# Tick spacing of the background generators for block compression and paired-head attention in the even layer

A Trainium2 kernel in Tile, reviewed for correctness before it was run.

## The reference

~~~python
import math
import jax, jax.numpy as jnp
from jax import lax
import numpy as np
D_MODEL = 2048
BATCH = 1
SEQ = 256
DEPTH = 2
N_EVEN = (DEPTH + 1) // 2
N_ODD = DEPTH // 2
NORM_EPS = 1e-6
NEG_INF = -1e30
FORCE_SCORE = 1e30
TINY = 1e-30
D_A = D_MODEL
A_DK = 128
A_HEADS = D_A // 128
A_DV = D_A // A_HEADS
A_QK = A_HEADS * A_DK
A_CHUNK = 64
D_B = D_MODEL
B_HEADS = 16
B_DH = D_B // B_HEADS
B_KV = 4
B_HPG = B_HEADS // B_KV
B_KVW = B_KV * B_DH
CMP_LEN = 32
CMP_STRIDE = 16
SEL_LEN = 64
SEL_TOPK = 16
WIN = 512
WIN_QB = 128
SEL_QB = 32
D_RNN = 2560
RG_BLOCKS = 10
RG_BS = D_RNN // RG_BLOCKS
CONV_W = 4
RG_C = 8.0
EVEN_SIZES = (A_QK, A_QK, D_A, D_A, D_B, B_KVW, B_KVW, B_KVW, B_KVW, B_KVW, B_KVW, 3 * B_HEADS, D_B)
EVEN_IN = sum(EVEN_SIZES)
EVEN_SPLIT_AT = tuple(int(v) for v in np.cumsum(EVEN_SIZES)[:-1])
EVEN_MIX = D_A + D_B
kernel_name = "hybrid_hgrn2_nsa_rglru_trunk"
def rms_norm(x, w):
    xf = x.astype(jnp.float32)
    y = xf * lax.rsqrt(jnp.mean(xf * xf, axis=-1, keepdims=True) + NORM_EPS)
    return (y * w.astype(jnp.float32)).astype(x.dtype)
def alibi_slopes(n):
    return jnp.asarray(2.0 ** (-8.0 * np.arange(1, n + 1) / n), dtype=jnp.float32)
def hgrn2(q, fz, v, lb, gain):
    bsz, T, _ = q.shape
    f32 = jnp.float32
    qf = jax.nn.silu(q.astype(f32))
    fz = fz.astype(f32)
    f = lb + (1.0 - lb) * jax.nn.sigmoid(fz)
    logf = jnp.log(jnp.maximum(f, TINY))
    k = (1.0 - lb) * jax.nn.sigmoid(-fz)
    vf = v.astype(f32)
    nc = T // A_CHUNK
    def to_chunks(a, d):
        return a.reshape(bsz, nc, A_CHUNK, A_HEADS, d).transpose(1, 0, 3, 2, 4)
    qc, kc, gc, vc = to_chunks(qf, A_DK), to_chunks(k, A_DK), to_chunks(logf, A_DK), to_chunks(vf, A_DV)
    causal = jnp.tril(jnp.ones((A_CHUNK, A_CHUNK), dtype=bool))[None, None, :, :, None]
    def step(S, inp):
        qt, kt, gt, vt = inp
        b = jnp.cumsum(gt, axis=2)
        o_inter = jnp.einsum('bhtk,bhkv->bhtv', qt * jnp.exp(b), S)
        rel = b[:, :, :, None, :] - b[:, :, None, :, :]
        decay = jnp.exp(jnp.where(causal, rel, NEG_INF))
        att = jnp.einsum('bhtk,bhsk,bhtsk->bhts', qt, kt, decay)
        o = o_inter + jnp.einsum('bhts,bhsv->bhtv', att, vt)
        b_last = b[:, :, -1:, :]
        S = jnp.exp(b_last[:, :, 0, :])[..., None] * S + jnp.einsum('bhsk,bhsv->bhkv', kt * jnp.exp(b_last - b), vt)
        return S, o
    S0 = jnp.zeros((bsz, A_HEADS, A_DK, A_DV), f32)
    _, o = lax.scan(step, S0, (qc, kc, gc, vc))
    o = o.transpose(1, 0, 3, 2, 4).reshape(bsz, T, A_HEADS, A_DV)
    o = o * lax.rsqrt(jnp.mean(o * o, axis=-1, keepdims=True) + NORM_EPS)
    return (o.reshape(bsz, T, D_A) * gain.astype(f32)).astype(q.dtype)
def nsa(q, kc, vc, ks, vs, kw, vw, gate_logits, pe_k, w1_k, w2_k, pe_v, w1_v, w2_v):
    bsz, T, _ = q.shape
    f32 = jnp.float32
    dt = q.dtype
    scale = B_DH ** -0.5
    slopes = alibi_slopes(B_HEADS).reshape(B_KV, B_HPG)
    def heads(a, n):
        return a.reshape(bsz, T, n, B_DH).transpose(0, 2, 1, 3)
    qh = heads(q, B_HEADS).reshape(bsz, B_KV, B_HPG, T, B_DH)
    pos = np.arange(T)
    n_cmp = (T - CMP_LEN) // CMP_STRIDE + 1
    cmp_idx = np.arange(n_cmp)[:, None] * CMP_STRIDE + np.arange(CMP_LEN)[None, :]
    def compress(a, pe, w1, w2):
        blk = heads(a, B_KV)[:, :, cmp_idx] + pe
        hid = jax.nn.silu(blk.reshape(bsz, B_KV, n_cmp, CMP_LEN * B_DH) @ w1)
        return hid @ w2
    Kc = compress(kc, pe_k, w1_k, w2_k)
    Vc = compress(vc, pe_v, w1_v, w2_v)
    dist_c = pos[:, None] - cmp_idx[None, :, -1]
    mask_c = dist_c >= 0
    s = jnp.einsum('bghtd,bgnd->bghtn', qh, Kc).astype(f32) * scale - slopes[..., None, None] * dist_c.astype(np.float32)
    p_cmp = jnp.where(mask_c, jax.nn.softmax(jnp.where(mask_c, s, NEG_INF), axis=-1), 0.0)
    o_cmp = jnp.einsum('bghtn,bgnd->bghtd', p_cmp.astype(dt), Vc)
    n_slc = T // SEL_LEN
    c_start = np.arange(n_cmp) * CMP_STRIDE
    s_start = np.arange(n_slc) * SEL_LEN
    overlap = ((c_start[:, None] <= s_start[None, :] + SEL_LEN - 1) &
               (c_start[:, None] + CMP_LEN - 1 >= s_start[None, :])).astype(np.float32)
    imp = jnp.einsum('bghtn,nj->bgtj', p_cmp, overlap)
    blk = np.arange(n_slc)[None, :]
    cur = (pos // SEL_LEN)[:, None]
    valid = blk <= cur
    forced = (blk == 0) | (blk == cur) | (blk == cur - 1)
    score = jnp.where(forced, FORCE_SCORE, jnp.where(valid, imp, NEG_INF))
    topk = min(SEL_TOPK, n_slc)
    _, idx = lax.top_k(score, topk)
    Ks = heads(ks, B_KV).reshape(bsz, B_KV, n_slc, SEL_LEN, B_DH)
    Vs = heads(vs, B_KV).reshape(bsz, B_KV, n_slc, SEL_LEN, B_DH)
    nqb = T // SEL_QB
    q_blocks = qh.reshape(bsz, B_KV, B_HPG, nqb, SEL_QB, B_DH).transpose(3, 0, 1, 2, 4, 5)
    idx_blocks = idx.reshape(bsz, B_KV, nqb, SEL_QB, topk).transpose(2, 0, 1, 3, 4)
    t_blocks = jnp.arange(T).reshape(nqb, SEL_QB)
    bi = jnp.arange(bsz)[:, None, None, None]
    gi = jnp.arange(B_KV)[None, :, None, None]
    offs = jnp.arange(SEL_LEN)
    def sel_block(args):
        qb, ib, tb = args
        kg = Ks[bi, gi, ib].reshape(bsz, B_KV, SEL_QB, topk * SEL_LEN, B_DH)
        vg = Vs[bi, gi, ib].reshape(bsz, B_KV, SEL_QB, topk * SEL_LEN, B_DH)
        kpos = (ib[..., None] * SEL_LEN + offs).reshape(bsz, B_KV, SEL_QB, topk * SEL_LEN)
        d = (tb[None, None, :, None] - kpos)[:, :, None]
        sb = jnp.einsum('bghqd,bgqsd->bghqs', qb, kg).astype(f32) * scale - slopes[:, :, None, None] * d.astype(f32)
        pb = jax.nn.softmax(jnp.where(d >= 0, sb, NEG_INF), axis=-1).astype(dt)
        return jnp.einsum('bghqs,bgqsd->bghqd', pb, vg)
    o_sel = lax.map(sel_block, (q_blocks, idx_blocks, t_blocks))
    o_sel = o_sel.transpose(1, 2, 3, 0, 4, 5).reshape(bsz, B_KV, B_HPG, T, B_DH)
    n_wb = T // WIN_QB
    span = WIN + WIN_QB
    kpos_w = np.arange(n_wb)[:, None] * WIN_QB - WIN + np.arange(span)[None, :]
    kidx = np.clip(kpos_w, 0, T - 1)
    Kw = heads(kw, B_KV)[:, :, kidx]
    Vw = heads(vw, B_KV)[:, :, kidx]
    qw = qh.reshape(bsz, B_KV, B_HPG, n_wb, WIN_QB, B_DH)
    d_w = pos.reshape(n_wb, WIN_QB)[:, :, None] - kpos_w[:, None, :]
    mask_w = (d_w >= 0) & (d_w < WIN) & (kpos_w[:, None, :] >= 0)
    sw = jnp.einsum('bghnqd,bgnkd->bghnqk', qw, Kw).astype(f32) * scale - slopes[:, :, None, None, None] * d_w.astype(np.float32)
    pw = jax.nn.softmax(jnp.where(mask_w, sw, NEG_INF), axis=-1).astype(dt)
    o_win = jnp.einsum('bghnqk,bgnkd->bghnqd', pw, Vw).reshape(bsz, B_KV, B_HPG, T, B_DH)
    g = jax.nn.sigmoid(gate_logits.astype(f32)).reshape(bsz, T, B_KV, B_HPG, 3).transpose(0, 2, 3, 1, 4)
    o = (g[..., 0:1] * o_cmp.astype(f32) + g[..., 1:2] * o_sel.astype(f32) + g[..., 2:3] * o_win.astype(f32))
    return o.transpose(0, 3, 1, 2, 4).reshape(bsz, T, D_B).astype(dt)
def rglru(xb, conv_w, conv_b, w_a, b_a, w_i, b_i, lam):
    bsz, T, _ = xb.shape
    f32 = jnp.float32
    xp = jnp.pad(xb, ((0, 0), (CONV_W - 1, 0), (0, 0)))
    xc = sum(xp[:, j:j + T] * conv_w[j] for j in range(CONV_W)) + conv_b
    xg = xc.reshape(bsz, T, RG_BLOCKS, RG_BS)
    r = jax.nn.sigmoid(jnp.einsum('btnd,nde->btne', xg, w_a).reshape(bsz, T, D_RNN).astype(f32) + b_a.astype(f32))
    i = jax.nn.sigmoid(jnp.einsum('btnd,nde->btne', xg, w_i).reshape(bsz, T, D_RNN).astype(f32) + b_i.astype(f32))
    log_a = -RG_C * jax.nn.softplus(-lam.astype(f32)) * r
    a = jnp.exp(log_a)
    u = jnp.sqrt(jnp.maximum(-jnp.expm1(2.0 * log_a), 0.0)) * (i * xc.astype(f32))
    def combine(c1, c2):
        a1, b1 = c1
        a2, b2 = c2
        return a1 * a2, a2 * b1 + b2
    _, h = lax.associative_scan(combine, (a, u), axis=1)
    return h.astype(xb.dtype)
def setup_inputs(seed: int = 0) -> dict:
    key = jax.random.key(seed)
    ks = jax.random.split(key, 24)
    nrm = jax.random.normal
    f32 = jnp.float32
    lo, hi = 0.9 ** (1.0 / RG_C), 0.999 ** (1.0 / RG_C)
    u = jax.random.uniform(ks[21], (N_ODD, D_RNN), f32, minval=lo, maxval=hi)
    return {
        'x': nrm(ks[0], (BATCH, SEQ, D_MODEL), f32),
        'norm_w': 1.0 + 0.02 * nrm(ks[1], (DEPTH, D_MODEL), f32),
        'final_norm_w': 1.0 + 0.02 * nrm(ks[2], (D_MODEL,), f32),
        'even_w_in': nrm(ks[3], (N_EVEN, D_MODEL, EVEN_IN), f32) * D_MODEL ** -0.5,
        'even_w_out': nrm(ks[4], (N_EVEN, EVEN_MIX, D_MODEL), f32) * EVEN_MIX ** -0.5,
        'hgrn_lb_logits': 0.5 * nrm(ks[5], (N_EVEN, A_QK), f32),
        'hgrn_norm_w': 1.0 + 0.02 * nrm(ks[6], (N_EVEN, D_A), f32),
        'cmp_pe_k': 0.02 * nrm(ks[7], (N_EVEN, CMP_LEN, B_DH), f32),
        'cmp_w1_k': nrm(ks[8], (N_EVEN, CMP_LEN * B_DH, B_DH), f32) * (CMP_LEN * B_DH) ** -0.5,
        'cmp_w2_k': nrm(ks[9], (N_EVEN, B_DH, B_DH), f32) * B_DH ** -0.5,
        'cmp_pe_v': 0.02 * nrm(ks[10], (N_EVEN, CMP_LEN, B_DH), f32),
        'cmp_w1_v': nrm(ks[11], (N_EVEN, CMP_LEN * B_DH, B_DH), f32) * (CMP_LEN * B_DH) ** -0.5,
        'cmp_w2_v': nrm(ks[12], (N_EVEN, B_DH, B_DH), f32) * B_DH ** -0.5,
        'odd_w_in': nrm(ks[13], (N_ODD, D_MODEL, 2 * D_RNN), f32) * D_MODEL ** -0.5,
        'odd_w_out': nrm(ks[14], (N_ODD, D_RNN, D_MODEL), f32) * D_RNN ** -0.5,
        'rg_conv_w': nrm(ks[15], (N_ODD, CONV_W, D_RNN), f32) * CONV_W ** -0.5,
        'rg_conv_b': 0.01 * nrm(ks[16], (N_ODD, D_RNN), f32),
        'rg_w_a': nrm(ks[17], (N_ODD, RG_BLOCKS, RG_BS, RG_BS), f32) * RG_BS ** -0.5,
        'rg_b_a': 0.01 * nrm(ks[18], (N_ODD, D_RNN), f32),
        'rg_w_i': nrm(ks[19], (N_ODD, RG_BLOCKS, RG_BS, RG_BS), f32) * RG_BS ** -0.5,
        'rg_b_i': 0.01 * nrm(ks[20], (N_ODD, D_RNN), f32),
        'rg_lambda': jnp.log(u) - jnp.log1p(-u),
    }
def reference(x, norm_w, final_norm_w, even_w_in, even_w_out, hgrn_lb_logits, hgrn_norm_w,
              cmp_pe_k, cmp_w1_k, cmp_w2_k, cmp_pe_v, cmp_w1_v, cmp_w2_v,
              odd_w_in, odd_w_out, rg_conv_w, rg_conv_b, rg_w_a, rg_b_a, rg_w_i, rg_b_i, rg_lambda):
    lb_sm = jax.nn.softmax(hgrn_lb_logits.astype(jnp.float32), axis=0)
    lb_all = jnp.cumsum(lb_sm, axis=0) - lb_sm[0]
    for layer in range(DEPTH):
        h = rms_norm(x, norm_w[layer])
        if layer % 2 == 0:
            e = layer // 2
            (a_q, a_f, a_i, a_g, b_q, b_kc, b_vc, b_ks, b_vs, b_kw, b_vw, b_gate, b_g) = jnp.split(
                h @ even_w_in[e], EVEN_SPLIT_AT, axis=-1)
            ya = hgrn2(a_q, a_f, a_i, lb_all[e], hgrn_norm_w[e]) * jax.nn.silu(a_g)
            yb = nsa(b_q, b_kc, b_vc, b_ks, b_vs, b_kw, b_vw, b_gate,
                     cmp_pe_k[e], cmp_w1_k[e], cmp_w2_k[e], cmp_pe_v[e], cmp_w1_v[e], cmp_w2_v[e]) * jax.nn.silu(b_g)
            y = jnp.concatenate([ya, yb], axis=-1) @ even_w_out[e]
        else:
            o = layer // 2
            xb, g = jnp.split(h @ odd_w_in[o], [D_RNN], axis=-1)
            hr = rglru(xb, rg_conv_w[o], rg_conv_b[o], rg_w_a[o], rg_b_a[o], rg_w_i[o], rg_b_i[o], rg_lambda[o])
            y = (hr * jax.nn.silu(g)) @ odd_w_out[o]
        x = x + y.astype(x.dtype)
    return rms_norm(x, final_norm_w)
_first_inputs = setup_inputs
def setup_inputs(seed=0):
    import zlib
    import numpy as np
    out = dict(_first_inputs(seed))
    spreads = {}
    factors = {'norm_w': 3.636,
     'final_norm_w': 7.632,
     'hgrn_norm_w': 19.197,
     'cmp_pe_k': 8.0,
     'cmp_w1_k': 3.317,
     'cmp_w2_k': 3.271,
     'cmp_pe_v': 39.002,
     'rg_conv_b': 10.017,
     'rg_b_a': 64.0,
     'rg_b_i': 64.0}
    for name, (base, spread) in spreads.items():
        noise = np.random.default_rng([zlib.crc32(name.encode()), seed]).standard_normal(out[name].shape)
        drawn = base * np.exp(spread * noise) if base else spread * noise
        out[name] = __import__('jax').numpy.asarray(drawn.astype(out[name].dtype))
    for name, factor in factors.items():
        out[name] = (out[name] * factor).astype(out[name].dtype)
    return out
_narrow_inputs = setup_inputs
def setup_inputs(seed=0):
    out = dict(_narrow_inputs(seed))
    wider = {'final_norm_w': 3.1,
     'hgrn_norm_w': 3.13,
     'cmp_pe_k': 5.22,
     'cmp_pe_v': 3.43,
     'rg_b_a': 3.76}
    for name, times in wider.items():
        mean = out[name].mean()
        out[name] = (mean + times * (out[name] - mean)).astype(out[name].dtype)
    return out
_drawn_inputs = setup_inputs
def setup_inputs(seed=0):
    import zlib
    import numpy as np
    out = dict(_drawn_inputs(seed))
    spreads = {}
    factors = {}
    for name, (base, spread) in spreads.items():
        noise = np.random.default_rng([zlib.crc32(name.encode()), seed]).standard_normal(out[name].shape)
        drawn = base * np.exp(spread * noise) if base else spread * noise
        out[name] = __import__('jax').numpy.asarray(drawn.astype(out[name].dtype))
    for name, factor in factors.items():
        out[name] = (out[name] * factor).astype(out[name].dtype)
    return out
~~~

## The kernel before

This version passed the check below.

Parts that the change does not touch are left out, as marked.

~~~python
from contextlib import ExitStack
import numpy as np
import concourse.bass as bass
import concourse.tile as tile
from concourse import mybir
from concourse._compat import with_exitstack
F32 = mybir.dt.float32
F32R = mybir.dt.float32r
U8 = mybir.dt.uint8
AF = mybir.ActivationFunctionType
ALU = mybir.AluOpType
AX = mybir.AxisListType
PSUM = bass.MemoryType.PSUM
P = 128
T = 256
D = 2048
KT = D // P
UC = 256
KC = 4
WP = KC * UC + 16
EPS = 1e-6
NEG = -1e30
TINY = 1e-30
HEADS = 16
SLOPES = [2.0 ** (-8.0 * (i + 1) / HEADS) for i in range(HEADS)]
SCALE = 128 ** -0.5
RNT = 20
AHEAD = 600
V_NW0, V_NW1, V_FW, V_LB, V_GAIN = 0, 16, 32, 48, 64
V_CW, V_CB, V_BA, V_BI, V_LAM = 80, 160, 180, 200, 220
V_PEK, V_PEV = 240, 272
NV = 304
C_ID, C_D0, C_D1, C_ROW, C_HEAD, C_I32, C_BLK, NCONST = 0, 128, 400, 928, 929, 931, 963, 967
def shape_constants():
# ... lines 35 to 37 left out
    def follows(w, d):
        n, u = 4 if d else 2, i[:32]
        t = u[(u // w) % n >= max(d, 1)]
        s = (i % 32)[:, None]
# ... lines 42 to 63 left out
def trunk_kernel(ctx: ExitStack, tc: tile.TileContext, x, vecs, consts, blocks, w_in, w_vg, w_out,
                 w1, w2, o_in, o_gate, o_out, out):
    nc = tc.nc
    V, S, TE = nc.vector, nc.scalar, nc.tensor
    ctx.enter_context(tc.manual_schedule(engines={mybir.EngineType.PE}))
    cst = ctx.enter_context(tc.tile_pool(name="cst", bufs=1))
    raw = ctx.enter_context(tc.tile_pool(name="raw", bufs=4))
    spl = ctx.enter_context(tc.tile_pool(name="spl", bufs=3))
    acc = ctx.enter_context(tc.tile_pool(name="acc", bufs=2, space=PSUM))
    sd = ctx.enter_context(tc.tile_pool(name="sd", bufs=4, space=PSUM))
    def bank():
        return sd.tile([P, 512], F32, name="sb")
    hx = cst.tile([P, KT, 2, T], F32R, name="hx")
    vec = cst.tile([P, NV], F32, name="vec")
    con = cst.tile([P, NCONST], F32, name="con")
    w2_sb = cst.tile([P, 2, P], F32, name="w2_sb")
    rB = cst.tile([P, T], F32, name="rB")
    rT = cst.tile([P, 2], F32, name="rT")
    ssum = cst.tile([P, 2, T], F32, name="ssum")
    ones = cst.tile([P, P], F32, name="ones")
    eps = cst.tile([P, 1], F32, name="eps")
# ... lines 85 to 114 left out
    def chunk(src, cols=KC * UC, pool=spl):
        r = raw.tile([P, KC * UC], F32, name="wr")
        nc.sync.dma_start(r[:, :cols] if len(src.shape) == 2 else
                          r[:, :cols].rearrange("p (k c) -> p k c", k=src.shape[1]), src)
        w = pool.tile([P, 2, WP if pool is spl else KC * UC], F32R, name="w")
# ... lines 120 to 129 left out
    def products(odd):
        return [(s, n, k) for s in ((1, 0) if odd else (0, 1)) for n in range(2) for k in range(KC)]
    first_products = [(s, n, k) for k in range(KC) for s in range(2) for n in range(2)]
    def unit_chunks(ps, srcs, act, cs):
        last = len(srcs) - 1
        for c in cs:
            todo = first_products if first_chunk else products(c % 2)
            w = first_chunk.pop() if first_chunk else chunk(srcs[c])
            for i, (s, n, k) in enumerate(todo):
                if todo is first_products and i == 8:
# ... lines 140 to 143 left out
                if s == 0:
                    TE.matmul(ps[:, n], wk, a, start=(c == 0 and k == 0), stop=stop, skip_group_check=True)
                else:
                    TE.matmul(ps[:, n, 0], wk, a[:, 0], start=False, stop=stop, skip_group_check=True)
            tick()
    def unit(srcs, act):
        ps = acc.tile([P, 2, 2, T], F32, name="ps")
        unit_chunks(ps, srcs, act, range(len(srcs)))
        return ps
    def unit_tok(src, units):
        ps = acc.tile([P, 2, 2, UC], F32, name="ps")
# ... lines 155 to 169 left out
    def two_units(srcs, act):
        pss = [acc.tile([P, 2, 2, T], F32, name="ps") for _ in srcs]
# ... lines 172 to 176 left out
    def normed(dst, ps, pool, name="sg"):
        t = pool.tile([P, 2, T], F32, name=name)
# ... lines 179 to 188 left out
    def x_tile(pieces=((0, KC),)):
        c = len(x_in)
        xt = x0.tile([P, KC, T], F32, name="xt", bufs=4)
        x_in.append(xt)
        for k0, k1 in pieces:
            nc.sync.dma_start(xt[:, k0:k1], x[:, c * KC + k0:c * KC + k1])
            with tc.high_priority(offset=AHEAD):
                for j in range(k0, k1):
                    scaled_split(c * KC + j, xt[:, j], vcol(V_NW0 + c * KC + j))
            yield
    def begin(src, pieces):
        r = raw.tile([P, KC * UC], F32, name="wr")
        w = spl.tile([P, 2, WP], F32R, name="w")
        xs = x_tile(pieces)
        for k0, k1 in pieces:
            cs = slice(k0 * UC, k1 * UC)
            nc.sync.dma_start(r[:, cs], src[:, cs])
            if k0 == 0:
                nc.sync.dma_start(vec[:, :V_NW1], vecs[:, :V_NW1])
            with tc.high_priority(offset=AHEAD):
                split(w[:, 0, cs], w[:, 1, cs], r[:, cs])
            next(xs)
        first_chunk.append(w)
    first_chunk = []
    def h_act(k):
        if k // KC >= len(x_in):
            next(x_tile())
        return hx[:, k]
    def unit_gate():
        ps = acc.tile([P, 2, 512], F32, name="ps")
        cols = UC + 48
        for k0 in range(0, KT, 3):
            n = min(3, KT - k0)
            w = chunk(w_vg[k0:k0 + n].rearrange("k p c -> p k c"), n * cols)
            for j in range(2):
                for k in range(n):
                    a = h_act(k0 + k)
                    ws = slice(k * cols, (k + 1) * cols)
                    ts = slice(j * P, (j + 1) * P)
                    mm3(ps[:, j, :cols], a[:, 0, ts], a[:, 1, ts], w[:, 0, ws], w[:, 1, ws],
                        k0 + k == 0, k0 + k == KT - 1)
            tick()
        return ps
    def even_unit(u):
        u -= u > 46
        return unit([w_in[u, c] for c in range(KT // KC)], h_act)
    def even_tok(u, units):
        u -= u > 46
        return unit_tok(w_in[u:u + units], units)
    def rB2(n=2):
        return rB.unsqueeze(1).broadcast_to([P, n, T])
    def rms_scale(also_tokens):
        ps = bank()
        for i in range(1 if also_tokens else 2):
            TE.matmul(ps[:, :T], ones, ssum[:, i], start=(i == 0), stop=(also_tokens or i == 1))
        S.activation(rB, ps[:, :T], AF.Sqrt, bias=eps, scale=1.0 / D)
        V.reciprocal(rB, rB)
        if also_tokens:
            p2 = bank()
            for j in range(2):
                TE.matmul(p2[:, 2 * j:2 * j + 2], ssum[:, 0, j * P:(j + 1) * P], ones[:, 0:2],
                          start=(j == 0), stop=(j == 1), skip_group_check=True)
            S.activation(rT, p2.rearrange("p (a b) -> p a b", b=2)[:, 0:2, 0], AF.Sqrt, bias=eps, scale=1.0 / D)
            V.reciprocal(rT, rT)
    def layer_0_scale():
        part = x0.tile([P, 2, T], F32, name="part")
        for c, xt in enumerate(x_in):
            sq = x0.tile([P, KC, T], F32, name="sq", bufs=2)
            S.activation(sq, xt, AF.Square)
            V.tensor_tensor(part, sq[:, 2:4] if c == 0 else part, sq[:, 0:2], op=ALU.add)
            if c:
                V.tensor_tensor(part, part, sq[:, 2:4], op=ALU.add)
        V.tensor_tensor(ssum[:, 0], part[:, 0], part[:, 1], op=ALU.add)
        yield 2
        rms_scale(True)
    tc.swap_default_side()
    edge = tc.alloc_tile_pool(name="edge", bufs=1)
    edge.tile([P, 24], F32, name="edge")
    yp = tc.alloc_tile_pool(name="yp", bufs=10)
    kv = tc.alloc_tile_pool(name="kv", bufs=1)
    tc.swap_default_side()
    x0 = tc.alloc_tile_pool(name="x0", bufs=1)
    def gated(pool, ps, name="tmp"):
        g = pool.tile([P, 2, T], F32, name=name)
        normed(g, ps, pool)
        s = pool.tile([P, 2, T], F32, name="sg")
        S.activation(s, g, AF.Tanh, scale=0.5)
        V.scalar_tensor_tensor(g, s, 1.0, g, op0=ALU.add, op1=ALU.mult)
        return g
    KH = kv.tile([P, 4, 544], F32R, name="KH")
    KL = kv.tile([P, 4, 544], F32R, name="KL")
    VH = kv.tile([P, 2, 2, 512], F32R, name="VH")
    VL = kv.tile([P, 2, 2, 512], F32R, name="VL")
    CV = kv.tile([96, 4, P], F32R, name="CV")
    gates = kv.tile([P, 2, 48], F32, name="gates")
    kv.tile([P, 16], F32, name="off")
    begin(w_in[40, 0], ((0, 1), (1, 2), (2, 4)))
    kc_ps = [acc.tile([P, 2, 2, T], F32, name="ps") for _ in range(2)]
    for c in range(KT // KC):
        for u in range(2):
            unit_chunks(kc_ps[u], [w_in[40 + u, i] for i in range(KT // KC)], h_act, (c,))
            if (c, u) == (1, 0):
                nc.sync.dma_start(vec[:, V_NW1:], vecs[:, V_NW1:])
            if (c, u) == (2, 0):
                h_act(12)
        if c == 2:
            start(layer_0_scale())
    drain()
    x0.release()
    tc.swap_default_side()
    cm = tc.alloc_tile_pool(name="cm", bufs=2)
    nc.sync.dma_start(w2_sb, w2)
    kcs = []
    for which, vpe in ((0, V_PEK), (1, V_PEV)):
        kc = cm.tile([P, 16, 66], F32, name="kc")
        V.tensor_copy(kc[:, :, 64:66], vcol(vpe, 32).rearrange("p (a b) -> p b a", b=16))
        for u in range(2):
            ps = kc_ps[u] if which == 0 else even_unit(42 + u)
            t = cm.tile([P, 2, T], F32, name="sg")
            S.copy(t, ps[:, :, 1])
            V.tensor_tensor(t, ps[:, :, 0], t, op=ALU.add)
            V.tensor_tensor(kc[:, :, 32 * u:32 * u + 32].rearrange("p b (g m) -> p g m b", g=2),
                            t.rearrange("p g (m b) -> p g m b", b=16),
                            rB.rearrange("p (m b) -> p m b", b=16).unsqueeze(1).broadcast_to([P, 2, 16, 16]), op=ALU.mult)
        kcs.append(kc)
    nc.sync.dma_start(con, consts)
    masks = cst.tile([P, 3, 48], U8, name="masks")
    cst.tile([P, 32], F32, name="pad")
    lb = cst.tile([P, KT], F32, name="lb")
    lb1 = cst.tile([P, KT], F32, name="lb1")
    mk = cm.tile([P, 3, 48], F32, name="mk", bufs=1)
    nc.sync.dma_start(mk, blocks)
    V.tensor_copy(masks, mk)
    e = cm.tile([P, KT], F32, name="e", bufs=1)
    z = cm.tile([P, KT], F32, name="z", bufs=1)
    V.tensor_tensor(e, vcol(V_LB, 16), vcol(V_LB, 16), op=ALU.subtract)
    S.activation(e, e, AF.Exp)
    V.reciprocal(z, e)
    V.tensor_tensor(e, e, z, op=ALU.mult)
    V.tensor_tensor(lb, e, e, op=ALU.subtract)
    V.tensor_scalar(lb1, lb, -1.0, 1.0, op0=ALU.mult, op1=ALU.add)
    lam = vcol(V_LAM, RNT)
    ab = cm.tile([P, RNT], F32, name="ab", bufs=1)
    ex = cm.tile([P, RNT], F32, name="ex", bufs=1)
    zz = cm.tile([P, RNT], F32, name="zz", bufs=1)
    z2 = cm.tile([P, RNT], F32, name="z2", bufs=1)
    po = cm.tile([P, RNT], F32, name="po", bufs=1)
    cpos = cst.tile([P, RNT], F32, name="cpos")
    cneg = cst.tile([P, RNT], F32, name="cneg")
    V.tensor_scalar(ab, lam, -1.0, None, op0=ALU.mult)
    V.tensor_tensor(ab, ab, lam, op=ALU.max)
    S.activation(ex, ab, AF.Exp, scale=-1.0)
    V.tensor_scalar(z2, ex, 2.0, None, op0=ALU.add)
    V.reciprocal(z2, z2)
    V.tensor_tensor(zz, ex, z2, op=ALU.mult)
    V.tensor_tensor(z2, zz, zz, op=ALU.mult)
    V.memset(po, 1.0 / 19.0)
    for n in range(17, 0, -2):
        V.tensor_tensor(po, po, z2, op=ALU.mult)
        V.tensor_scalar(po, po, 1.0 / n, None, op0=ALU.add)
    V.tensor_tensor(po, po, zz, op=ALU.mult)
    V.tensor_scalar(ab, lam, -1.0, 0.0, op0=ALU.mult, op1=ALU.max)
    V.scalar_tensor_tensor(ab, po, 2.0, ab, op0=ALU.mult, op1=ALU.add)
    V.tensor_scalar(cpos, ab, 8.0, None, op0=ALU.mult)
    V.tensor_scalar(cneg, ab, -8.0, None, op0=ALU.mult)
    def compress(which, kc):
        pc = bank()
        for c in range(4):
            r = cm.tile([P, KC * UC], F32, name="w1", bufs=2)
            nc.sync.dma_start(r, w1[which, c])
            for i in range(8):
                b = 8 * c + i
                for m in range(0, P, 32):
                    TE.matmul(pc[m:m + 32, 66 * (b // 16):66 * (b // 16) + 66], r[:, i * P + m:i * P + m + 32],
                              kc[:, b % 16], start=(b == 0), stop=(b == 31), skip_group_check=True)
            yield 1
        ts = cm.tile([P, 2, 66], F32, name="cs", bufs=1)
        S.copy(ts, pc[:, :132].rearrange("p (a b) -> p a b", a=2))
        bias = cm.tile([P, 1], F32, name="cb", bufs=1)
        V.tensor_tensor(bias, ts[:, 0, 64:65], ts[:, 1, 65:66], op=ALU.add)
        hp = cm.tile([P, 4, 16], F32, name="hp", bufs=1)
        sg = cm.tile([P, 4, 16], F32, name="hs", bufs=1)
        V.memset(hp, 0.0)
        V.tensor_tensor(hp[:, :, 0:15], ts[:, 0, 0:64].rearrange("p (g m) -> p g m", g=4)[:, :, 0:15],
                        ts[:, 1, 0:64].rearrange("p (g m) -> p g m", g=4)[:, :, 1:16], op=ALU.add)
        V.tensor_scalar(hp[:, :, 0:15], hp[:, :, 0:15], bias, None, op0=ALU.add)
        S.activation(sg, hp, AF.Sigmoid)
        V.tensor_tensor(hp, hp, sg, op=ALU.mult)
        yield 2
        pc = bank()
        if which == 0:
            TE.matmul(pc[:, :64], w2_sb[:, 0], hp.rearrange("p g m -> p (g m)"), start=True, stop=True)
            cv = cm.tile([P, 4, 16], F32, name="cv", bufs=1)
            S.copy(cv, pc[:, :64].rearrange("p (g m) -> p g m", g=4))
            split(KH[:, :, 0:16], KL[:, :, 0:16], cv)
        else:
            hp6 = cm.tile([P, 4, 6, 16], F32, name="hp6", bufs=1)
            V.tensor_copy(hp6, hp.unsqueeze(2).broadcast_to([P, 4, 6, 16]))
            for g in range(4):
                TE.matmul(pc[:96, g * P:g * P + P], hp6[:, g].rearrange("p a m -> p (a m)"), w2_sb[:, 1],
                          start=(g == 0), stop=(g == 3), skip_group_check=True)
            cw = cm.tile([96, 4, P], F32, name="cw", bufs=1)
            S.copy(cw, pc[:96].rearrange("p (g d) -> p g d", g=4))
            S.copy(CV, cw)
            V.tensor_tensor(CV[64:96], cw[64:96], CV[64:96], op=ALU.subtract)
    start(compress(0, kcs[0]))
    for br, u0 in ((0, 44), (1, 48)):
        for u in range(2):
            ps = even_unit(u0 + u)
            t = cm.tile([P, 2, T], F32, name="tmp")
            normed(t, ps, cm)
            tv = t.rearrange("p g (b s) -> p g b s", b=2)
            def dst(k):
                return k[:, 2 * u:2 * u + 2, 16:528].rearrange("p g (b r s) -> p g b r s", b=2, r=2)[:, :, :, br]
            split(dst(KH), dst(KL), tv)
        if br == 0:
            start(compress(1, kcs[1]))
    t = cm.tile([P, 2, UC], F32, name="tmp")
    ps = unit_gate()
    for j in range(2):
        S.activation(t[:, j], ps[:, j, :UC], AF.Copy, scale=rT[:, j:j + 1])
        S.activation(gates[:, j], ps[:, j, UC:UC + 48], AF.Sigmoid, scale=rT[:, j:j + 1])
    V.tensor_scalar(gates, gates, 0.5, None, op0=ALU.mult)
    split(VH[:, 0, :, 0:UC], VL[:, 0, :, 0:UC], t)
    t = cm.tile([P, 2, UC], F32, name="tmp")
    normed_tok(t, even_tok(47, 1), 1)
    split(VH[:, 0, :, UC:2 * UC], VL[:, 0, :, UC:2 * UC], t)
    t = cm.tile([P, 2, 2 * UC], F32, name="tw", bufs=1)
    normed_tok(t, even_tok(50, 2), 2)
    split(VH[:, 1], VL[:, 1], t)
    drain()
    cm.release()
    at = tc.alloc_tile_pool(name="at", bufs=2)
    tc.swap_default_side()
    def attention(p, qh, ql):
        g = p // 2
        probs = []
        pc = at.tile([P, 2, 3, 2, 16], F32, name="pc")
        yield 2
        for j in range(2):
            nk = 272 if j == 0 else 528
            dd = con[:, C_D0:C_D0 + 272] if j == 0 else con[:, C_D1:C_D1 + 528]
            pr = at.tile([P, 2, nk], F32, name=f"pr{j}")
            mx = at.tile([P, 2, 3], F32, name="mx")
            zs = at.tile([P, 2, 3], F32, name="zs")
            def branch(h, br):
                return (pr[:, h, 0:16] if br == 0 else
                        pr[:, h, 16:nk].rearrange("p (b r s) -> p b r s", r=2, s=P)[:, :, br - 1])
            for h in range(2):
                qs = slice(j * P, (j + 1) * P)
                c0 = 0
                for wdt in ((272,) if j == 0 else (272, 256)):
                    ps = bank()
                    ks = slice(c0, c0 + wdt)
                    mm3(ps[:, :wdt], qh[:, h, qs], ql[:, h, qs], KH[:, g, ks], KL[:, g, ks], True, True)
                    V.scalar_tensor_tensor(pr[:, h, ks], dd[:, ks], SLOPES[2 * p + h] / SCALE, ps[:, :wdt],
                                           op0=ALU.mult, op1=ALU.add)
                    c0 += wdt
                V.tensor_reduce(mx[:, h, 1:3], pr[:, h, 16:nk].rearrange("p (b r s) -> p r b s", r=2, s=P),
                                axis=AX.XY, op=ALU.max)
                if j == 1 and h == 0:
                    yield 1
            V.tensor_reduce(mx[:, :, 0], pr[:, :, 0:16], axis=AX.X, op=ALU.max)
            V.tensor_scalar(mx, mx, -SCALE, None, op0=ALU.mult)
            for h in range(2):
                for br in range(3):
                    S.activation(branch(h, br), branch(h, br), AF.Exp, bias=mx[:, h, br:br + 1], scale=SCALE,
                                 accum_out=zs[:, h, br:br + 1])
            V.reciprocal(zs, zs)
            V.tensor_tensor(zs, zs, gates[:, j, 6 * p:6 * p + 6].rearrange("p (h b) -> p h b", h=2), op=ALU.mult)
            if j == 0:
                V.tensor_tensor(zs[:, :, 0], zs[:, :, 0],
                                con[:, C_ROW:C_ROW + 1].broadcast_to([P, 2]), op=ALU.mult)
            for h in range(2):
                V.tensor_scalar(pc[:, j, :, h], branch(h, 0).unsqueeze(1).broadcast_to([P, 3, 16]), zs[:, h, 0:1], None,
                                op0=ALU.mult)
                V.tensor_scalar(branch(h, 1), branch(h, 1), zs[:, h, 1:2], None, op0=ALU.mult)
                S.activation(branch(h, 2), branch(h, 2), AF.Copy, scale=zs[:, h, 2:3])
            probs.append(pr)
            yield 1 + j
        vs = slice(g * P, g * P + P)
        todo = []
        for j, pr in enumerate(probs):
            tiles = [(br, b) for br in range(2) for b in range(j + 1)]
            parts = []
            for b0 in range(0, len(tiles), 2):
                pt = bank()
                for i, (br, b) in enumerate(tiles[b0:b0 + 2]):
                    c0 = 16 + b * 256 + br * P
                    for h in range(2):
                        TE.transpose(pt[:, 256 * i + P * h:256 * i + P * h + P], pr[:, h, c0:c0 + P], ident)
                th = at.tile([P, 512], F32R, name="th")
                tl = at.tile([P, 512], F32R, name="tl")
                split(th, tl, pt)
                for i, (br, b) in enumerate(tiles[b0:b0 + 2]):
                    hs_ = slice(256 * i, 256 * i + 256)
                    parts.append((VH[:, br, b, vs], VL[:, br, b, vs], th[:, hs_], tl[:, hs_]))
            todo.append(parts)
            if j == 1:
                pt = bank()
                for i in range(2):
                    TE.transpose(pt[:96, i * P:i * P + P], pc[:, i].rearrange("p a h m -> p (a h m)"), ident)
                ct = at.tile([96, 2, 2, P], F32R, name="ct")
                for h in range(2):
                    src = pt[:96, 0:T].rearrange("p (j t) -> p j t", j=2)
                    hm = con[:96, C_HEAD + h:C_HEAD + h + 1]
                    S.activation(ct[:, :, h], src, AF.Copy, scale=hm)
                    V.scalar_tensor_tensor(ct[32:64, :, h], src[32:64], hm[32:64], ct[32:64, :, h],
                                           op0=ALU.mult, op1=ALU.subtract)
            yield 3 - j
        po = bank()
        for j, parts in enumerate(todo):
            for n, part in enumerate(parts):
                mm3(po[:, 256 * j:256 * j + 256], *part, j == 0 and n == 0, False)
            if j == 1:
                TE.matmul(po, CV[:, g], ct.rearrange("p j h t -> p (j h t)"), start=False, stop=True,
                          skip_group_check=True)
            yield 1
        if p == 0:
            at.tile([P, 16], F32, name="off", bufs=1)
        y = at.tile([P, 2, T], F32, name="tmp")
        V.tensor_tensor(y.rearrange("p h (j t) -> p j h t", j=2), po.rearrange("p (j h t) -> p j h t", j=2, h=2),
                        sils[p].rearrange("p h (j t) -> p j h t", j=2), op=ALU.mult)
        yB.append(y_parts(y))
    def y_parts(y):
        yx = yp.tile([P, 2, 2, T], F32R, name="yx")
        split(yx[:, :, 0], yx[:, :, 1], y)
        return yx
    def hgrn_products(p):
        return (lambda: even_unit(8 + p)), (lambda: even_unit(p))
    def query(p):
        ps = even_unit(32 + p)
        t = at.tile([P, 2, T], F32, name="tmp")
        normed(t, ps, at)
        qh = at.tile([P, 2, T], F32R, name="qh")
        ql = at.tile([P, 2, T], F32R, name="ql")
        split(qh, ql, t)
        start(attention(p, qh, ql))
    def gate(p):
        sils.append(gated(at, even_unit(52 + p), "sil"))
    yB, yA, sils = [], [], []
    for p in range(7):
        query(p)
        if p < 6:
            gate(p)
    query(7)
    gate(6)
    gate(7)
    first = [lambda ps=f(): ps for f in hgrn_products(0)]
    drain()
    at.release()
    kv.release()
    tc.swap_default_side()
    X1 = tc.alloc_tile_pool(name="X1", bufs=1)
    tc.swap_default_side()
    x1 = X1.tile([P, KT, T], F32, name="x1")
    def y_act(ys):
        return lambda k: ys[k // 2][:, k % 2]
    def out_proj_b():
        for u in range(8):
            us = slice(2 * u, 2 * u + 2)
            xr = hg.tile([P, 2, T], F32, name="tmp")
            nc.sync.dma_start(xr, x[:, us])
            ps = unit([w_out[u, 4 + c] for c in range(4)], y_act(yB))
            V.tensor_tensor(x1[:, us], ps[:, :, 0], xr, op=ALU.add)
            V.tensor_tensor(x1[:, us], ps[:, :, 1], x1[:, us], op=ALU.add)
    hg = tc.alloc_tile_pool(name="hg", bufs=2)
    def hgrn_pair(p, ps_f, ps_q):
        ps = ps_f()
        g = hg.tile([P, 2, T], F32, name="tmp")
        normed(g, ps, hg)
        f = hg.tile([P, 4, P], F32, name="f")
        k = hg.tile([P, 4, P], F32, name="k")
        f2 = f.rearrange("p (h j) t -> p h (j t)", h=2)
        k2 = k.rearrange("p (h j) t -> p h (j t)", h=2)
        S.activation(f2, g, AF.Sigmoid)
        S.activation(k2, g, AF.Sigmoid, scale=-1.0)
        for h in range(2):
            c = slice(2 * p + h, 2 * p + h + 1)
            V.tensor_scalar(f2[:, h], f2[:, h], lb1[:, c], lb[:, c], op0=ALU.mult, op1=ALU.add)
            V.tensor_scalar(k2[:, h], k2[:, h], lb1[:, c], None, op0=ALU.mult)
        V.tensor_scalar(f, f, TINY, None, op0=ALU.max)
        ps = ps_q()
        g = hg.tile([P, 2, T], F32, name="tmp")
        normed(g, ps, hg)
        s = hg.tile([P, 2, T], F32, name="sg")
        S.activation(s, g, AF.Sigmoid)
        q = hg.tile([P, 16, 48], F32, name="q")
        V.tensor_tensor(q[:, :, 0:32], g.rearrange("p h (b t) -> p (h b) t", t=32),
                        s.rearrange("p h (b t) -> p (h b) t", t=32), op=ALU.mult)
        v = hg.tile([P, 2, 2 * UC], F32, name="v") if p % 2 == 0 else values[0]
        values[:] = [v]
        start(hgrn(p, q, f, k, v[:, :, p % 2 * UC:p % 2 * UC + UC]))
        if p % 2 == 0:
            normed_tok(v, even_tok(16 + p, 2), 2)
    def hgrn(p, q, f, k, v):
        qe = q[:, :, 0:32].rearrange("p m (n a) -> p m n a", a=2)
        fe = f.rearrange("p j (m n a) -> p (j m) n a", n=16, a=2)
        qo = q[:, :, 32:48]
        qg = hg.tile([P, 4, P], F32, name="qg")
        kg = hg.tile([P, 4, P], F32, name="kg")
        qge = qg.rearrange("p j (m n a) -> p (j m) n a", n=16, a=2)
        kge = kg.rearrange("p j (n a) -> p j n a", a=2)
        ke = k.rearrange("p j (n a) -> p j n a", a=2)
        fk = f.rearrange("p j (n a) -> p j n a", a=2)
        V.tensor_tensor(qo, qe[:, :, :, 1], fe[:, :, :, 1], op=ALU.mult)
        V.tensor_tensor(qge[:, :, :, 0], qe[:, :, :, 0], fe[:, :, :, 0], op=ALU.mult)
        V.tensor_tensor(qge[:, :, :, 1], qo, fe[:, :, :, 0], op=ALU.mult)
        V.tensor_tensor(kge[:, :, :, 0], ke[:, :, :, 0], fk[:, :, :, 1], op=ALU.mult)
        V.tensor_copy(kge[:, :, :, 1], ke[:, :, :, 1])
        gend = hg.tile([P, 4 * 64], F32, name="g2")
        V.tensor_tensor(gend.rearrange("p (j n) -> p j n", j=4), fk[:, :, :, 0], fk[:, :, :, 1], op=ALU.mult)
        att = hg.tile([P, 4, P], F32, name="att")
        near = hg.tile([P, 4, 32], F32, name="near")
        def in_blocks(o, kk, qq, first):
            for j in range(4):
                for m in range(4):
                    bs = slice(32 * m, 32 * m + 32)
                    TE.matmul(o[bs, 48 * j:48 * j + 48], kk[:, j, bs], qq[:, 4 * j + m], start=(first and j == 0),
                              stop=True, skip_group_check=True)
        kgs, qxs = [kg], []
        for w in (2, 8):
            n = 32 // (4 * w)
            qx = hg.tile([P, 16, 48], F32, name="qx")
            x1_ = qx[:, :, 0:24].rearrange("p m (n c) -> p m n c", n=n)
            x2_ = qx[:, :, 24:40].rearrange("p m (n c) -> p m n c", n=n)
            x3_ = qx[:, :, 40:48].rearrange("p m (n c) -> p m n c", n=n)
            kn = hg.tile([P, 4, P], F32, name=f"kg{w}", bufs=1)
            qv = qg.rearrange("p j (m n c) -> p (j m) n c", m=4, n=n)
            kv_ = kgs[-1].rearrange("p j (m n c) -> p (j m) n c", m=4, n=n)
            kw = kn.rearrange("p j (m n c) -> p (j m) n c", m=4, n=n)
            gv = gend.rearrange("p (m n a) -> p m n a", m=16, a=4)
            def of(t, b):
                return t[:, :, :, b * w:b * w + w]
            def g_(b):
                return gv[:, :, :, b:b + 1].broadcast_to([P, 16, n, w])
            S.copy(x1_, qv[:, :, :, w:])
            S.copy(of(kw, 3), of(kv_, 3))
            V.tensor_tensor(x2_[:, :, :, 0:w], of(qv, 2), g_(1), op=ALU.mult)
            V.tensor_tensor(x2_[:, :, :, w:], of(qv, 3), g_(2), op=ALU.mult)
            V.tensor_tensor(x3_, x2_[:, :, :, w:], g_(1), op=ALU.mult)
            V.tensor_tensor(of(qv, 1), of(qv, 1), g_(0), op=ALU.mult)
            V.tensor_tensor(of(qv, 2), x2_[:, :, :, 0:w], g_(0), op=ALU.mult)
            V.tensor_tensor(of(qv, 3), x3_, g_(0), op=ALU.mult)
            g2 = hg.tile([P, 3, 16 * n], F32, name=f"g{w}")
            gf = gend.rearrange("p (n a) -> p n a", a=4)
            V.tensor_tensor(g2[:, 0], gf[:, :, 2], gf[:, :, 3], op=ALU.mult)
            V.tensor_tensor(g2[:, 1], gf[:, :, 1], g2[:, 0], op=ALU.mult)
            V.tensor_tensor(g2[:, 2], gf[:, :, 0], g2[:, 1], op=ALU.mult)
            V.tensor_tensor(of(kw, 2), of(kv_, 2), g_(3), op=ALU.mult)
            for b in range(2):
                gb = g2[:, 1 - b].rearrange("p (m n) -> p m n", m=16).unsqueeze(3).broadcast_to([P, 16, n, w])
                V.tensor_tensor(of(kw, b), of(kv_, b), gb, op=ALU.mult)
            gend = g2[:, 2]
            kgs.append(kn)
            qxs.append(qx)
        kg = kgs[-1]
        G = gend.rearrange("p (j n) -> p j n", n=4)
        def grown(dst, src, g):
            V.tensor_tensor(dst, src, g.unsqueeze(3).broadcast_to(list(src.shape)) if len(src.shape) == 4 else
                            g.unsqueeze(2).broadcast_to(list(src.shape)), op=ALU.mult)
        g2 = hg.tile([P, 4, 2], F32, name="g64", bufs=1)
        V.tensor_tensor(g2, G[:, :, 0:4:2], G[:, :, 1:4:2], op=ALU.mult)
        q64 = hg.tile([P, 4, 64], F32, name="q64", bufs=1)
        k64 = hg.tile([P, 4, 64], F32, name="k64", bufs=1)
        S.copy(q64[:, :, 0:32], qg[:, :, 64:96])
        grown(q64[:, :, 32:64], qg[:, :, 96:128], G[:, :, 2])
        grown(k64[:, :, 0:32], kg[:, :, 0:32], G[:, :, 1])
        S.copy(k64[:, :, 32:64], kg[:, :, 32:64])
        q128 = hg.tile([P, 2, P], F32, name="q128", bufs=1)
        k128 = hg.tile([P, 2, P], F32, name="k128", bufs=1)
# ... lines 660 to 664 left out
        S.copy(k128[:, :, 96:128], kg[:, 0:4:2, 96:128])
        yield 8
        fine, mid, wide = bank(), bank(), bank()
        in_blocks(fine[:, 0:192], k, q, True)
# ... lines 669 to 708 left out
        far = hg.tile([P, 2, P], F32, name="far", bufs=1)
        S.copy(far, wide[:, :256].rearrange("p (h c) -> p h c", h=2))
        yield 3
        po = bank()
        for h in range(2):
# ... lines 714 to 720 left out
        o2 = hg.tile([P, 4, P], F32, name="wk")
        m = hg.tile([P, 4], F32, name="m")
# ... lines 723 to 726 left out
        on = hg.tile([P, 4, P], F32, name="wk")
        V.tensor_tensor(on, pov, m.unsqueeze(2).broadcast_to([P, 4, P]), op=ALU.mult)
        yield 5 if p % 2 else 13
        pt = bank()
        for j in range(4):
            TE.transpose(pt[:, P * j:P * j + P], on[:, j], ident)
        ot = yp.tile([P, 2, T], F32, name="yx")
# ... lines 734 to 737 left out
    for p in range(8):
        hgrn_pair(p, *(first if p == 0 else hgrn_products(p)))
        if p == 1:
            out_proj_b()
# ... lines 742 to 746 left out
    def add_squares(u, pool):
        s = pool.tile([P, 2, T], F32, name="sg")
        S.activation(ssum if u == 0 else s, x1[:, 2 * u:2 * u + 2], AF.Square)
        if u:
            V.tensor_tensor(ssum, ssum, s, op=ALU.add)
    at = tc.alloc_tile_pool(name="od", bufs=2)
# ... lines 753 to 760 left out
    def layer_1_scale():
        yield 3
        rms_scale(False)
    start(layer_1_scale())
    hs = []
    def rg_block(n, ps):
        xp = at.tile([P, 2, T + 8], F32, name="xp")
        V.memset(xp[:, :, 0:3], 0.0)
        normed(xp[:, :, 3:T + 3], ps, at)
        xc = at.tile([P, 2, T], F32, name="xc")
# ... lines 771 to 776 left out
        ch = at.tile([P, 2, T], F32R, name="xch")
        cl = at.tile([P, 2, T], F32R, name="xcl")
        split(ch, cl, xc)
        if n == 0:
            at.tile([P, 16], F32, name="off", bufs=1)
        w = chunk(o_gate[n], pool=at)
        yield 8
        r = at.tile([P, 2, T], F32, name="r")
        ig = at.tile([P, 2, T], F32, name="ig")
# ... lines 786 to 793 left out
        a = at.tile([P, 2, T], F32, name="a")
# ... lines 795 to 798 left out
        m = at.tile([P, 2, T], F32, name="m")
# ... lines 800 to 805 left out
        hr = at.tile([P, 2, T], F32, name="hr", bufs=4)
# ... lines 807 to 824 left out
    def all_but_last():
        V.tensor_tensor(ssum[:, 0], ssum[:, 0], ssum[:, 1], op=ALU.add)
        yield 2
        sum_squares(ssum[:, 0], True)
    def last_unit(srcs, act):
        ps = acc.tile([P, 2, 2, T], F32, name="ps")
        low = [bank() for _ in range(2)]
        last = len(srcs) - 1
        for cs in [(c,) for c in range(last - 1)] + [(last - 1, last)]:
            ws = [chunk(srcs[c]) for c in cs]
            for s in range(2):
                for n in range(2):
                    for c, w in zip(cs, ws):
                        for k in range(KC):
                            a = act(c * KC + k)
                            wk = w[:, s, k * UC + n * P:k * UC + n * P + P]
                            o = low[n][:, :T] if s else ps[:, n]
                            TE.matmul(o, wk, a[:, 0] if s else a, start=(c == 0 and k == 0),
                                      stop=(c == last and k == KC - 1), skip_group_check=True)
            tick()
        return ps, low
    for u in range(7):
        if u == 0:
            early = two_units([[o_out[v, c] for c in range(5)] for v in range(2)], y_act(yO))
        ps = early[u] if u < 2 else unit([o_out[u, c] for c in range(5)], y_act(yO))
        us = slice(2 * u, 2 * u + 2)
        for i in range(2):
# ... lines 852 to 859 left out
    sq = at.tile([P, 2, T], F32, name="sg")
# ... lines 861 to 868 left out
    dg = at.tile([P, 2, P], F32, name="dg", bufs=1)
# ... lines 870 to 917 left out
def kernel(**inputs):
# ... lines 919 to 924 left out
    for name, a in layout(inputs).items():
        a = np.ascontiguousarray(a)
        arrays[f"in_{name}"] = a
        args.append(nc.dram_tensor(f"in_{name}", a.shape, _mybir.dt.from_np(a.dtype), kind="ExternalInput").ap())
    args.append(nc.dram_tensor("out_0", (P, KT, T), _mybir.dt.float32, kind="ExternalOutput").ap())
# ... lines 930 to 935 left out
~~~

## The change

The change retunes when background work is interleaved with the projection units on the tensor engine. Compression now issues its `w1` chunks two at a time with the same total of ticks. Attention waits eight ticks, one query-plus-gate period, between the transposes of its first and second token halves, so the second half lines up with the next pair's first half. The last pair keeps the short wait so that its tail still ends under the first recurrent products.

~~~diff
--- before.py
+++ after.py
@@ -360,9 +360,10 @@
                 b = 8 * c + i
                 for m in range(0, P, 32):
                     TE.matmul(pc[m:m + 32, 66 * (b // 16):66 * (b // 16) + 66], r[:, i * P + m:i * P + m + 32],
                               kc[:, b % 16], start=(b == 0), stop=(b == 31), skip_group_check=True)
-            yield 1
+            if c % 2:
+                yield 2
         ts = cm.tile([P, 2, 66], F32, name="cs", bufs=1)
         S.copy(ts, pc[:, :132].rearrange("p (a b) -> p a b", a=2))
         bias = cm.tile([P, 1], F32, name="cb", bufs=1)
         V.tensor_tensor(bias, ts[:, 0, 64:65], ts[:, 1, 65:66], op=ALU.add)
@@ -494,9 +495,9 @@
                     hm = con[:96, C_HEAD + h:C_HEAD + h + 1]
                     S.activation(ct[:, :, h], src, AF.Copy, scale=hm)
                     V.scalar_tensor_tensor(ct[32:64, :, h], src[32:64], hm[32:64], ct[32:64, :, h],
                                            op0=ALU.mult, op1=ALU.subtract)
-            yield 3 - j
+            yield (8 if p < 7 else 3) if j == 0 else 2
         po = bank()
         for j, parts in enumerate(todo):
             for n, part in enumerate(parts):
                 mm3(po[:, 256 * j:256 * j + 256], *part, j == 0 and n == 0, False)
~~~

## The check

The check is the build for the chip, then a run in the instruction-level simulator with its race detector on. The run must end, and the outputs must be finite and agree with the reference within bounds. The ways it can end:

A. it passes
B. a data race: two accesses to the same memory (SBUF, PSUM or DRAM) that nothing orders, a PSUM bank conflict among them
C. a semaphore race: a wait that different increments can meet, or an increment or clear that is not ordered with a wait and can change what the wait sees
D. deadlock or hang: instructions wait on each other for ever, whether the build finds the cycle, the simulator stops, or the run times out
E. NaN or inf turns up in an output or on the way
F. wrong values: finite, but they differ from the reference by more than the check allows
G. a read of memory that was never written or still holds another tile's data, or an access out of bounds
H. the build refuses the kernel: no space, an operand or instruction that the hardware rules do not allow, or a check of the builder such as low-precision accumulation
I. the chip stops the program with an error

## The review, before the run

No operand, shape or dtype changes. The change moves code order on PE, which is held by `tc.manual_schedule(engines={mybir.EngineType.PE})`, and the order of first writes in each tag. Slot lifetimes are therefore the risk. `start`, `tick` and `drain` are not shown. They are taken to run all generators side by side, resuming each after the yielded number of ticks.

**Compression.** The old waits were 1, 1, 1, 1 and the new ones are 2, 2, so evacuation comes at the same tick. `w1` has `bufs=2`, and the two chunks issued together fill exactly those two. One bank is held as before, and the `start`/`stop` flags are untouched. Safe.

**Attention clock.** `unit_chunks` ticks once per chunk, so a unit is 4 ticks. With t counted from `start(attention(p, qh, ql))`, scores are at 2, 3, 4 and j=0 transposes at 6. For p<7, j=1 transposes are at 14, `po` at 16 and 17, `y` at 18. For p=7 these are 9, 11, 12, 13. Pairs start at 8p up to p=6 (48). Pair 6 has no gate before `query(7)`, so pair 7 starts at 52.

**Other tags, two slots each.**
- `sil`: written at t=4, read at 18; the write two pairs later is at 20. In the tail, `sil(7)` comes at 60 and `y(5)` at 58. Safe.
- `pr1`: pair 7 writes at 55, pair 5's transposes read at 54. Safe.
- `pc`: pair 7 writes at 54, after pair 5's transposes in the same tick by start order. Safe.
- `ct`, `qh`, `ql`, `pr0`: at most two are live.

**`th`/`tl` and `bank()`, steady state.** Each pair makes three `th` tiles, one for j=0 and two for j=1, in two slots. All are last read in the `po` loop. At tick 8p+6, pair p-1 writes its second tile. Its third waits for `po` j=0, and pair p's first waits for `po` j=1. Two banks stay held, `po` takes a third, and PE moves on. No cycle.

**`th`/`tl` and `bank()`, the tail.** Pair 6 reaches its j=0 transposes at 54, j=1 at 62, and `po` at 64 and 65. Pair 7 reaches j=0 at 58, j=1 at 61, and `po` at 63 and 64. Pair 7 overtakes pair 6, and both j=1 blocks precede either `po`. A constant offset in `start` or `yield` does not alter this, because both pairs make the same number of yields.

1. By 58 pair 5 is finished, and the two `th` slots hold 6's first and 7's first. They are released only by `mm3(po[...])` at 64 and 63.
2. At 61 pair 7 transposes into two banks. `split(th, tl, pt)` cannot write because no `th` slot is free, so both banks stay held. The bank for its `pc` transposes is freed through `ct`.
3. At 62 pair 6 transposes into two more banks, with the same blocked `split`. All four `sd` slots are now held.
4. Pair 6's next `pt = bank()`, for `TE.transpose(pt[:96, ...], pc[:, i]...)`, needs a fifth bank. PE stops there. The `po` products that would release a `th` slot come later in PE order, and their banks come later in the same tag.

This is a closed cycle. `sd` waits for `split`, `split` waits for `th`, `th` waits for `po`, and `po` waits behind the `pc` transposes. PSUM has no spare bank: the Trainium skill's PSUM page gives eight banks of 2 KiB per partition. `acc` takes four (two tiles of 4 KiB) and `sd` takes four.

The earlier code put pair 6's j=1 at 57 and its `po` at 59 and 60, before pair 7's j=1 at 61. The cycle did not arise there.

**Other classes.** Arithmetic and accumulation flags are unchanged, so wrong values or NaN would need a new ordering fault. No tile is grown, so space is unchanged.

The place that deserves the least trust is `yield (8 if p < 7 else 3) if j == 0 else 2` for pairs 6 and 7. The build should find the slot deadlock. The remaining doubt is the hidden tick code.

A 0.10, B 0.01, C 0.01, D 0.84, E 0.005, F 0.01, G 0.01, H 0.01, I 0.005.

Forecast: D.

## The result

The version deadlocked.

~~~text
DeadlockException: Deadlock detected!
Tile th_4191 (needed by I-4193, InstTensorCopy from kernel.py::113) is waiting for a slot of tag 'th' (without tag= or offset=, a tile's tag is its name) of pool 'at' (bufs=2); all of that tag's slots are held by th_3910, th_4110.
Tile sb_4251 (needed by I-4252, InstMatmult from kernel.py::491) is waiting for a slot of tag 'sb' (without tag= or offset=, a tile's tag is its name) of pool 'sd' (bufs=4); all of that tag's slots are held by sb_4186, sb_4195, sb_4233, sb_4242.
Tile w_4370 (needed by I-4371, InstTensorCopy from kernel.py::113) is waiting for a slot of tag 'w' (without tag= or offset=, a tile's tag is its name) of pool 'spl' (bufs=3); all of that tag's slots are held by w_4261, w_4289, w_4331.
Tile wr_4548 (needed by I-4549, InstDMACopy from kernel.py::117) is waiting for a slot of tag 'wr' (without tag= or offset=, a tile's tag is its name) of pool 'raw' (bufs=4); all of that tag's slots are held by wr_4368, wr_4394, wr_4415, wr_4531.
If the tiles on a line above must be live at the same time, raise bufs= for their tag or give some of them another tag.
  line 931, in kernel: with _tile.TileContext(nc) as tc:
~~~

## The repair

A later version passed the same check. Against the failing version:

~~~diff
--- before.py
+++ after.py
@@ -462,60 +462,54 @@
                                 con[:, C_ROW:C_ROW + 1].broadcast_to([P, 2]), op=ALU.mult)
             for h in range(2):
                 V.tensor_scalar(pc[:, j, :, h], branch(h, 0).unsqueeze(1).broadcast_to([P, 3, 16]), zs[:, h, 0:1], None,
                                 op0=ALU.mult)
                 V.tensor_scalar(branch(h, 1), branch(h, 1), zs[:, h, 1:2], None, op0=ALU.mult)
                 S.activation(branch(h, 2), branch(h, 2), AF.Copy, scale=zs[:, h, 2:3])
             probs.append(pr)
             yield 1 + j
         vs = slice(g * P, g * P + P)
-        todo = []
+        y = at.tile([P, 2, T], F32, name="tmp")
         for j, pr in enumerate(probs):
             tiles = [(br, b) for br in range(2) for b in range(j + 1)]
             parts = []
             for b0 in range(0, len(tiles), 2):
                 pt = bank()
                 for i, (br, b) in enumerate(tiles[b0:b0 + 2]):
                     c0 = 16 + b * 256 + br * P
                     for h in range(2):
                         TE.transpose(pt[:, 256 * i + P * h:256 * i + P * h + P], pr[:, h, c0:c0 + P], ident)
-                th = at.tile([P, 512], F32R, name="th")
-                tl = at.tile([P, 512], F32R, name="tl")
+                th = at.tile([P, 512], F32R, name="th", bufs=3)
+                tl = at.tile([P, 512], F32R, name="tl", bufs=3)
                 split(th, tl, pt)
                 for i, (br, b) in enumerate(tiles[b0:b0 + 2]):
                     hs_ = slice(256 * i, 256 * i + 256)
                     parts.append((VH[:, br, b, vs], VL[:, br, b, vs], th[:, hs_], tl[:, hs_]))
-            todo.append(parts)
-            if j == 1:
-                pt = bank()
-                for i in range(2):
-                    TE.transpose(pt[:96, i * P:i * P + P], pc[:, i].rearrange("p a h m -> p (a h m)"), ident)
-                ct = at.tile([96, 2, 2, P], F32R, name="ct")
-                for h in range(2):
-                    src = pt[:96, 0:T].rearrange("p (j t) -> p j t", j=2)
-                    hm = con[:96, C_HEAD + h:C_HEAD + h + 1]
-                    S.activation(ct[:, :, h], src, AF.Copy, scale=hm)
-                    V.scalar_tensor_tensor(ct[32:64, :, h], src[32:64], hm[32:64], ct[32:64, :, h],
-                                           op0=ALU.mult, op1=ALU.subtract)
-            yield (8 if p < 7 else 3) if j == 0 else 2
-        po = bank()
-        for j, parts in enumerate(todo):
+            pt = bank()
+            TE.transpose(pt[:96, 0:P], pc[:, j].rearrange("p a h m -> p (a h m)"), ident)
+            ct = at.tile([96, 2, P], F32R, name="ct")
+            for h in range(2):
+                hm = con[:96, C_HEAD + h:C_HEAD + h + 1]
+                S.activation(ct[:, h], pt[:96, 0:P], AF.Copy, scale=hm)
+                V.scalar_tensor_tensor(ct[32:64, h], pt[32:64, 0:P], hm[32:64], ct[32:64, h],
+                                       op0=ALU.mult, op1=ALU.subtract)
+            yield 3 if j == 0 else 2
+            po = bank()
             for n, part in enumerate(parts):
-                mm3(po[:, 256 * j:256 * j + 256], *part, j == 0 and n == 0, False)
-            if j == 1:
-                TE.matmul(po, CV[:, g], ct.rearrange("p j h t -> p (j h t)"), start=False, stop=True,
-                          skip_group_check=True)
-            yield 1
+                mm3(po[:, 0:T], *part, n == 0, False)
+            TE.matmul(po[:, 0:T], CV[:, g], ct.rearrange("p h t -> p (h t)"), start=False, stop=True,
+                      skip_group_check=True)
+            ts = slice(j * P, (j + 1) * P)
+            V.tensor_tensor(y[:, :, ts], po[:, 0:T].rearrange("p (h t) -> p h t", h=2), sils[p][:, :, ts], op=ALU.mult)
+            if j == 0:
+                yield 5 if p < 7 else 1
         if p == 0:
             at.tile([P, 16], F32, name="off", bufs=1)
-        y = at.tile([P, 2, T], F32, name="tmp")
-        V.tensor_tensor(y.rearrange("p h (j t) -> p j h t", j=2), po.rearrange("p (j h t) -> p j h t", j=2, h=2),
-                        sils[p].rearrange("p h (j t) -> p j h t", j=2), op=ALU.mult)
         yB.append(y_parts(y))
     def y_parts(y):
         yx = yp.tile([P, 2, 2, T], F32R, name="yx")
         split(yx[:, :, 0], yx[:, :, 1], y)
         return yx
     def hgrn_products(p):
         return (lambda: even_unit(8 + p)), (lambda: even_unit(p))
     def query(p):
         ps = even_unit(32 + p)
~~~

## Which parts matter

Each of these was run through the same check:

- only the part of the repair at lines 481 to 482 (from `th = at.tile([P, 512], F32R, name="th")`) of the failing version: was refused by the build ("ValueError: Not enough space for pool "at" with 50.1875 kb per partition, max_allocated=0 in MemoryType.SB. There was 49.8125 kb per partition left /   Pool allocated at kernel.py:422 /   line 932, in kernel: trunk_kernel(tc, *args)")
- the repair without its part at lines 481 to 482 (from `th = at.tile([P, 512], F32R, name="th")`) of the failing version: passed the check

## Why

The fault is `yield (8 if p < 7 else 3) if j == 0 else 2`, which replaced `yield 3 - j`. `todo` keeps each pair's j=0 `th` and `tl` tiles alive until the `po` loop, which runs only after the j=1 transposes. The new line stretches the wait between the j=0 and j=1 transposes to eight ticks for pairs 0 to 6 but keeps three for pair 7, so the j=0 tiles wait ten ticks for the first `po` products in the former and five in the latter.

With the yields counted as ticks, and one tick per chunk, the tail reads as follows.
- Pair 6 starts at 48. Its j=0 transposes are at 54, j=1 at 62, `po` at 64 and 65.
- Pair 7 starts at 52. Its j=0 transposes are at 58, j=1 at 61, `po` at 63 and 64.

Both j=1 blocks therefore precede every `po` product of either pair.

The tool's numbers agree. A j=1 trip over `b0` takes nine numbers: one bank, four transposes, two tiles and two for `split`. So `sb_4186` leads to `th_4191` and I-4193, and `sb_4195` is the second trip. `sb_4233` and `sb_4242` have the same stride. `sb_4251` with I-4252 at line 491 is the `pc` transpose that follows them.

After `sb_4195` the `pc` block takes 4204 to 4211. A chunk takes 21 numbers (three for `wr`, its DMA and `w`, two for `split`, 16 matmuls), which fills 4212 to 4232. The two j=1 blocks are thus one tick apart. After the second `pc` block (to 4258) and one more chunk (4259 to 4279), seven numbers remain before the next chunk. They fit one `po` bank and six products, so the first `po` comes after I-4252.

In code order the wait closes like this.
1. `th_3910` and `th_4110` come first and fill both `th` slots. Their last readers are the later `mm3(po[...])`.
2. I-4193 waits for a `th` slot. Banks 4186, 4195, 4233 and 4242 stay held behind blocked splits.
3. I-4252 needs a fifth `sb` bank, and there are four.
4. PE keeps code order under `manual_schedule`, so the `po` products that would release `th` stand behind I-4252.

The `w` and `wr` lines are backlog. The matmuls that would free `w_4261`, `w_4289` and `w_4331` also come after I-4252, and `wr_4368` waits on I-4371.

The repair moves `po` into the j loop. Each half now runs transposes, then `yield 3 if j == 0 else 2`, then its own products, and only then the next half. A pair's j=0 `th` is released before its j=1 transposes exist. In the tail, pair 6's j=0 `po` is at 57 and pair 7's at 61, and both j=1 blocks are at 62. One pair's splits can then hold two banks while the other pair's `po` takes a third. This is a cure by order.

`bufs=3` on `th` and `tl` is not needed: the repair without it passed. Alone it was refused for space, 50.1875 kb against 49.8125 kb, so whether a third slot would break the cycle is unsettled. In the full repair the halved `ct` frees 2 kb (two slots of 1 kb), which covers that shortfall. The split `ct` and `y` follow from giving each half its own `po`; they were not run apart.

The `compress` hunk is unrelated: its work is drained before `at` is allocated, and the repaired version keeps it. Restoring `yield 3 - j` while keeping that hunk is the smallest candidate, not run.

## On a chip

The build stops, so no program reaches a chip. If these slot waits were emitted as they stand, PE would wait for a bank whose release depends on its own later instructions, and the run would hang. This rests on the code order, and on the Trainium skill's page on debugging hangs, which names an unsatisfiable set of dependencies or semaphore waits as a usual cause.

## The review in hindsight

The forecast was right, and for the right cause. The deciding step was to work out absolute ticks for the last two pairs instead of stopping at the steady state: "Pair 7 overtakes pair 6, and both j=1 blocks precede either `po`." The steady state at eight ticks per pair closes without a cycle, and a reader who checked only that would have passed the change.

The review then counted the holders: two `th` slots with the two j=0 tiles, four `sb` banks behind blocked splits, and the `pc` transposes as the fifth request. The message shows exactly that: two `th` holders, four `sb` holders, and the waiter at line 491.

It also noted that a constant offset in `start` or `yield` does not alter the argument, because both pairs make the same number of yields. That made the forecast depend less on the missing lines, though the review still named the hidden tick code as its remaining doubt. It did not mention the `w` and `wr` backlog, which is only a consequence.

## What to carry to other kernels

When a change alters the delay inside interleaved generators, recompute the absolute position of every block for the last trips, where the spacing or the delay differs from the steady state. Look for a later generator overtaking an earlier one, and count the slots held by tiles whose readers come after the next allocation on an engine kept in code order. Consuming each half before producing the next can remove such a cycle without more slots. Adding slots may not fit, as the refused run here shows.
